# A change to a kernel

A Trainium2 kernel in raw Bass. Each change is traced through the code before it is run; then its result is given, and at the end why.

## The inputs

From the reference program:

~~~python
D_MODEL = 1024
BATCH = 1
SEQ = 1024
DEPTH = 2
A_HEADS = 8
A_HEAD_DIM = 64
A_WIDTH = A_HEADS * A_HEAD_DIM
IDX_HEADS = 8
IDX_DIM = 64
TOPK_MAX = 256
Q_BLOCK = 128
REL_BUCKETS = 32
REL_MAX_DIST = 128
B_HEADS = 4
B_KEY_DIM = 64
B_VAL_DIM = 128
B_KEY_WIDTH = B_HEADS * B_KEY_DIM
B_VAL_WIDTH = B_HEADS * B_VAL_DIM
GATE_RANK = 16
GATE_NORMALIZER = 16.0
GLA_CHUNK = 64
LRU_WIDTH = D_MODEL
LRU_BLOCKS = 4
LRU_BLOCK_DIM = LRU_WIDTH // LRU_BLOCKS
CONV_WIDTH = 4
LRU_C = 8.0
EPS = 1e-6
N_EVEN = (DEPTH + 1) // 2
N_ODD = DEPTH // 2
EVEN_SPLIT_SIZES = (
    A_WIDTH, A_WIDTH, A_WIDTH, A_WIDTH,
    IDX_HEADS * IDX_DIM, IDX_DIM, IDX_HEADS,
    B_KEY_WIDTH, B_KEY_WIDTH, B_VAL_WIDTH,
    B_VAL_WIDTH, GATE_RANK,
)
EVEN_IN = sum(EVEN_SPLIT_SIZES)
MIX_WIDTH_EVEN = A_WIDTH + B_VAL_WIDTH
kernel_name = "hybrid_dsa_gla_rglru_sandwich"
_drawn_inputs = setup_inputs
def setup_inputs(seed: int = 0) -> dict:
    key = jax.random.key(seed)
    ks = jax.random.split(key, 20)
    f32 = jnp.float32
    def nrm(k, shape, scale):
        return jax.random.normal(k, shape, f32) * scale
    u = jax.random.uniform(ks[16], (N_ODD, LRU_WIDTH), f32, 0.9, 0.999)
    a0 = u ** (1.0 / LRU_C)
    return {
        'x': nrm(ks[0], (BATCH, SEQ, D_MODEL), 1.0),
        'rel_bias': nrm(ks[1], (REL_BUCKETS, A_HEADS), 0.2),
        'pre_norm': 1.0 + nrm(ks[2], (DEPTH, D_MODEL), 0.05),
        'post_norm': 1.0 + nrm(ks[3], (DEPTH, D_MODEL), 0.05),
        'even_w_in': nrm(ks[4], (N_EVEN, D_MODEL, EVEN_IN), D_MODEL ** -0.5),
        'even_gate_w2': nrm(ks[5], (N_EVEN, GATE_RANK, B_KEY_WIDTH), GATE_RANK ** -0.5),
        'even_gate_b2': nrm(ks[6], (N_EVEN, B_KEY_WIDTH), 0.1),
        'even_w_out': nrm(ks[7], (N_EVEN, MIX_WIDTH_EVEN, D_MODEL), MIX_WIDTH_EVEN ** -0.5),
        'odd_w_in': nrm(ks[8], (N_ODD, D_MODEL, 2 * LRU_WIDTH), D_MODEL ** -0.5),
        'odd_conv_w': nrm(ks[9], (N_ODD, CONV_WIDTH, LRU_WIDTH), CONV_WIDTH ** -0.5),
        'odd_conv_b': nrm(ks[10], (N_ODD, LRU_WIDTH), 0.02),
        'odd_w_a': nrm(ks[11], (N_ODD, LRU_BLOCKS, LRU_BLOCK_DIM, LRU_BLOCK_DIM), LRU_BLOCK_DIM ** -0.5),
        'odd_b_a': nrm(ks[12], (N_ODD, LRU_WIDTH), 0.02),
        'odd_w_x': nrm(ks[13], (N_ODD, LRU_BLOCKS, LRU_BLOCK_DIM, LRU_BLOCK_DIM), LRU_BLOCK_DIM ** -0.5),
        'odd_b_x': nrm(ks[14], (N_ODD, LRU_WIDTH), 0.02),
        'odd_lambda': jnp.log(a0) - jnp.log1p(-a0),
        'odd_w_out': nrm(ks[15], (N_ODD, LRU_WIDTH, D_MODEL), LRU_WIDTH ** -0.5),
    }
def setup_inputs(seed=0):
    import zlib
    import numpy as np
    out = dict(_drawn_inputs(seed))
    spreads = {}
    factors = {'rel_bias': 3.087, 'odd_b_a': 22.387, 'odd_b_x': 8.0}
    for name, (base, spread) in spreads.items():
        noise = np.random.default_rng([zlib.crc32(name.encode()), seed]).standard_normal(out[name].shape)
        drawn = base * np.exp(spread * noise) if base else spread * noise
        out[name] = __import__('jax').numpy.asarray(drawn.astype(out[name].dtype))
    for name, factor in factors.items():
        out[name] = (out[name] * factor).astype(out[name].dtype)
    return out
~~~

## The kernel

This version passes the check below. Parts that the changes do not touch are left out, as marked.

~~~python
from contextlib import ExitStack, contextmanager
from itertools import zip_longest
import numpy as np
import concourse.bass as bass
from concourse import mybir
F32 = mybir.dt.float32
F32R = mybir.dt.float32r
BF16 = mybir.dt.bfloat16
I32 = mybir.dt.int32
ALU = mybir.AluOpType
ACT = mybir.ActivationFunctionType
P = 128
T = 1024
D = 1024
NT = T // P
KD = D // P
HALF = 512
A_HEADS, A_DIM = 8, 64
PAIRS = A_HEADS // 2
TOPK = 256
B_HEADS, B_KEY, B_VAL = 4, 64, 128
CHUNK = 64
NCH = T // CHUNK
RANK = 16
BUCKETS, MAX_DIST = 32, 128
NEAR = 2 * P
LRU_BLOCKS = 4
EPS = 1e-6
LRU_C = 8.0
NEG = -3.0e38
AQ, AK, AV, AG = 0, 512, 1024, 1536
# ... lines 32 to 37 left out
LOGIT_SCALE = (A_DIM ** -0.5, 1.0)
# ... lines 39 to 42 left out
        self.sem, self.n = sem, 0
    def __call__(self, ins, by=1):
# ... lines 45 to 48 left out
def rounds(eng, count, *per_round):
    bases = [t.n for t, _ in per_round]
    with eng.Fori(0, count) as i:
        for (t, step), base in zip(per_round, bases):
            t.n = base + i * step
        yield i
    for (t, step), base in zip(per_round, bases):
        t.n = base + count * step
def build(nc, x, rel_bias, pre_norm, post_norm, even_w_in, even_gate_w2, gate_b2, even_w_out,
          odd_w_in, odd_channels, odd_w_a, odd_w_x, odd_w_out, near_buckets, out):
    ctx = ExitStack()
    KB = 1024
    BASE = 16512
    R0, R1, R2, R3 = BASE, BASE + 64 * KB, BASE + 128 * KB, BASE + 168 * KB
    R4 = R3 + 39424
    def at(name, shape, dt, offset):
        return nc.alloc_sbuf_tensor_at(name, shape, dt, offset=offset)
    def dram(name, shape):
        return nc.dram_tensor(name, shape, F32).ap()
    def sem(name):
        return ctx.enter_context(nc.semaphore(name))
    hH = at("hH", [P, KD, T], F32R, R0)
    hL = at("hL", [P, KD, T], F32R, R0 + 32 * KB)
    woH = at("woH", [P, KD, D], F32R, R0)
    woL = at("woL", [P, KD, D], F32R, R0 + 32 * KB)
    y = at("y", [P, KD, T], F32, R0)
    xc = at("xc", [P, 2, T], F32, R0 + 32 * KB)
    xcH = at("xcH", [P, 2, T], F32R, R0 + 40 * KB)
    xcL = at("xcL", [P, 2, T], F32R, R0 + 48 * KB)
    raw = at("raw", [P, 2, KD, P], F32, R2)
    raw_row = at("raw_row", [P, 2, D], F32, R2)
    wH = at("wH", [P, 4, KD, P], F32R, R2 + 8 * KB)
    wL = at("wL", [P, 4, KD, P], F32R, R2 + 24 * KB)
# ... lines 82 to 146 left out
    mixT = at("mixT", [P, KD, T], F32, R1 + 16 * KB)
    g_back = at("g_back", [P, NT, B_HEADS * B_VAL], F32, R3)
    gt = at("gt", [P, 2, T], F32, R2 + 16 * KB)
    sg = at("sg", [P, 2, T], F32, R2 + 32 * KB)
    msH = at("msH", [P, 2, KD, P], F32R, R2 + 16 * KB)
    msL = at("msL", [P, 2, KD, P], F32R, R2 + 32 * KB)
    xt1 = at("xt1", [P, 2, D], F32, R3)
    tmp1 = at("tmp1", [P, 2, D], F32, R3 + 8 * KB)
    hn1 = at("hn1", [P, 2, D], F32, R3 + 16 * KB)
    junk2 = at("junk2", [P, D], BF16, R3 + 24 * KB)
    wpre1 = at("wpre1", [P, D], F32, R3 + 26 * KB)
# ... lines 158 to 179 stand in the diff
    ssq, rms, rstd = small[:, 2:10], small[:, 10:18], small[:, 18:26]
    mx, nmx, lsum, rl = small[:, 176:180], small[:, 180:184], small[:, 30:34], small[:, 172:176]
    b2 = small[:, 34:36]
# ... lines 183 to 185 left out
    conv_w = small[:, 68:100].rearrange("p (c j) -> p c j", j=4)
    conv_b, bias_a, bias_x = small[:, 100:108], small[:, 108:116], small[:, 116:124]
    lam, lam_e, lam_p, lam_n = (small[:, 124 + 8 * n:132 + 8 * n] for n in range(4))
    lam_z = small[:, 164:172]
    ps = ctx.enter_context(nc.psum_tensor("ps", [P, 8, HALF], F32))
# ... lines 191 to 196 left out
    def row(a):
        return bass.AP(tensor=a.tensor, offset=a.offset, ap=[[0, P], [1, D]])
    C_BQK, C_BV, C_AG, C_BG, C_AV, C_PAIR, C_WOE, C_ODD, C_WOO = 4, 8, 12, 16, 20, 24, 32, 40, 56
# ... lines 200 to 214 left out
    raw_in = [sem("raw_in0"), sem("raw_in1")]
    mixed_in, mixed_pad, mixed_hi, mixed_lo = sem("mixed_in"), sem("mixed_pad"), sem("mixed_hi"), sem("mixed_lo")
    w_hi, w_lo = sem("w_hi"), sem("w_lo")
# ... lines 218 to 228 left out
        sem(n) for n in ("kn_full", "kn_ready", "att_full", "att_ready", "u_full", "st_ready", "o_full", "o_out", "gla_norm", "gla_scaled"))
    gla_root, upper_used = sem("gla_root"), sem("upper_used")
    gla_out = [sem("gla_out0"), sem("gla_out1")]
    near_in = [sem(f"near_in{i}") for i in range(4)]
    near_ready = sem("near_ready")
    s_full, s_masked, max_ready, exp_done = ([sem(f"{n}{e}") for e in range(2)] for n in ("s_full", "s_masked", "max_ready", "exp_done"))
    turn_full, turn_out, pv_done, out_done = sem("turn_full"), sem("turn_out"), sem("pv_done"), sem("out_done")
    gt_in = [sem("gt_in0"), sem("gt_in1")]
    g_back_in, sig_done, silu_done, mixT_full, mix_done = (sem(n) for n in ("g_back_in", "sig_done", "silu_done", "mixT_full", "mix_done"))
    row_in, units_begun = sem("row_in"), sem("units_begun")
    ms_hi, ms_lo, mix_full, post_rms, post_done, x1_ready = (sem(n) for n in ("ms_hi", "ms_lo", "mix_full", "post_rms", "post_done", "x1_ready"))
    x1_in, x1_out = [sem("x1_in0"), sem("x1_in1")], [sem("x1_out0"), sem("x1_out1")]
    rms1_ready, h1_ready, h1_turned, h1h_done, h1l_done = (sem(n) for n in ("rms1_ready", "h1_ready", "h1_turned", "h1h_done", "h1l_done"))
    par_in, lam_1, lam_3 = sem("par_in"), sem("lam_1"), sem("lam_3")
# ... lines 243 to 253 stand in the diff
    def PAIR_BANK(p, f):
        return (0, 7)[f % 2] if p == 0 else 0
    def keys(qb):
# ... lines 257 to 287 left out
    def _(sp):
        def load_raw(c):
            if c >= 2:
                sp.wait_ge(w_lo, c - 1)
            starts = {0: IQ, C_BQK: BQ, C_BV: BV, C_AG: AG, C_BG: BG, C_AV: AV}
            if c < C_PAIR:
                at_col = starts[c // 4 * 4] + c % 4 * P
                src = w_even[:, :, at_col:at_col + P]
            elif c < C_WOE:
                at_col = (AQ, AK)[c % 2] + (c - C_PAIR) // 2 * P
                src = w_even[:, :, at_col:at_col + P]
            elif c < C_ODD or c >= C_WOO:
                k = c - (C_WOE if c < C_ODD else C_WOO)
                w = even_w_out if c < C_ODD else odd_w_out
# ... lines 302 to 309 stand in the diff
            if t >= 2:
                sp.wait_ge(h_ready, t - 1)
            sp.dma_start(xt0[:, t % 2, :], x[0, t * P:(t + 1) * P, :]).then_inc(x_in[t % 2], 16)
        sp.dma_start(wpre0[:, :], row(pre_norm[0])).then_inc(small_in, 16)
        load_x(0)
        load_x(1)
        load_raw(0)
        load_raw(1)
# ... lines 318 to 363 left out
        for k in range(2, KD):
            load_raw(C_WOE + k)
        load_raw(C_ODD)
        load_raw(C_ODD + 1)
        sp.wait_ge(out_done, NU)
        sp.dma_start(g_back[:, :, :], gla_d.rearrange("(t p) n -> p t n", p=P)).then_inc(g_back_in, 16)
        sp.dma_start(wpost[:, :], row(post_norm[0])).then_inc(row_in, 16)
        for k in range(KD):
# ... lines 372 to 377 stand in the diff
            if t < NT:
                if t >= 2:
                    sp.wait_ge(x1_out[t % 2], 16 * (t // 2))
                    sp.wait_ge(h1_ready, t - 1)
                sp.dma_start(xt1[:, t % 2, :], x[0, t * P:(t + 1) * P, :]).then_inc(x1_in[t % 2], 16)
            if t >= 1 and t - 1 < NT:
                u = t - 1
                sp.wait_ge(x1_ready, u + 1)
                sp.dma_start(x1_d[u * P:(u + 1) * P, :], xt1[:, u % 2, :]).then_inc(x1_out[u % 2], 16)
        for e in range(2):
            sp.wait_ge(x1_out[e], 16 * NT // 2)
        sp.wait_ge(h1_ready, NT)
        def load_gates(n):
# ... lines 391 to 407 stand in the diff
            sp.wait_ge(x2_ready, t + 1)
            sp.dma_start(out[0, t * P:(t + 1) * P, :], tmp2[:, t % 2, :]).then_inc(o2_out[t % 2], 16)
            if t + 2 < NT:
                sp.dma_start(xt2[:, t % 2, :], x1_d[(t + 2) * P:(t + 3) * P, :]).then_inc(x2_in[t % 2], 16)
        for e in range(2):
            sp.wait_ge(o2_out[e], 16 * NT // 2)
    @block.gpsimd
# ... lines 415 to 424 stand in the diff
        pool.memset(ident[:, :], 0.0).then_inc(pool_step, 1)
        pool.memset(epst, EPS).then_inc(const_done, 1)
# ... lines 427 to 432 left out
        for c in range(4):
            low(c)
        pool.wait_ge(mixed_hi, 1)
        pool.tensor_tensor(mxL[:, :, :], rawm[:, :, :], mxH[:, :, :].bitcast(F32), ALU.subtract).then_inc(mixed_lo, 1)
# ... lines 437 to 489 left out
        def near_bias(u):
# ... lines 491 to 497 left out
            dst = mask_of(qb)[:, (qb + 1) * P - w:]
# ... lines 499 to 501 left out
        for a in range(1, STEPS):
# ... lines 503 to 511 left out
            if 25 <= a < 33:
                low(C_WOE + a - 25)
        for k in range(KD):
            pool.wait_ge(sig_done, k + 1)
            pool.tensor_tensor(sg[:, k % 2, :], gt[:, k % 2, :], sg[:, k % 2, :], ALU.mult).then_inc(silu_done, 1)
        low(C_ODD)
        low(C_ODD + 1)
        for t in range(NT):
            pool.wait_ge(ms_hi, t + 1)
            if t >= 2:
# ... lines 522 to 551 stand in the diff
            act.wait_ge(raw_in[c % 2], 16 * (c // 2 + 1))
            if C_WOE <= c < C_ODD or c >= C_WOO:
# ... lines 554 to 562 stand in the diff
            act.activation(wH[:, dst_slot(c), :, :], raw[:, c % 2, :, :], ACT.Copy).then_inc(w_hi, 1)
        steps = Tally(act_step)
        def own(ins):
            steps(ins)
            act.wait_ge(act_step, steps.n)
        def square(t, tile, ss, junk):
            own(act.activation(junk[:, :], tile, ACT.Square, accum_out=ss[:, t:t + 1]))
        def root(t, ss, done):
            act.activation(rms[:, t:t + 1], ss[:, t:t + 1], ACT.Sqrt, bias=epst, scale=1.0 / D).then_inc(done, 1)
# ... lines 572 to 607 left out
        for hf in range(2):
# ... lines 609 to 678 left out
        for t in range(NT + 1):
# ... lines 680 to 684 left out
            if t:
# ... lines 686 to 692 left out
                act.activation(g_st[:, u % 2, :], ps[:, b, :], ACT.Copy)
                for h in range(B_HEADS):
                    ins = act.activation(gjunk[:, h, :], ps[:, b, h * B_VAL:(h + 1) * B_VAL], ACT.Square,
                                         accum_out=gssq[:, u * B_HEADS + h:u * B_HEADS + h + 1])
                ins.then_inc(o_out, 1)
                act.wait_ge(o_out, u + 1)
                four = slice(u * B_HEADS, (u + 1) * B_HEADS)
                act.activation(grms[:, four], gssq[:, four], ACT.Sqrt, bias=epst, scale=1.0 / B_VAL).then_inc(gla_root, 1)
# ... lines 701 to 707 stand in the diff
            if p >= 2:
                act.wait_ge(s_full[1], NT * (p - 1))
            act.activation(qkH[p % 2][:, j, hf * HALF:(hf + 1) * HALF], ps[:, PAIR_BANK(p, f), :], ACT.Copy,
                           scale=LOGIT_SCALE[j]).then_inc(proj_high, 1)
        def high_pair(c):
            act.wait_ge(raw_in[c % 2], 16 * (c // 2 + 1))
            act.wait_ge(proj_full, Q_PAIR + 4 * ((c - C_PAIR) // 2 - 1) + 3 + c % 2)
            act.activation(wH[:, c % 2, :, :], raw[:, c % 2, :, :], ACT.Copy).then_inc(w_hi, 1)
# ... lines 716 to 763 left out
        for t in range(NT + 1):
            if t < NT:
                b = S_BANK[t % 2]
                act.wait_ge(mix_full, t + 1)
                own(act.activation(junk2[:, :].rearrange("p (b w) -> p b w", b=2), ps[:, b:b + 2, :], ACT.Square, accum_out=ssq[:, t:t + 1]))
                root(t, ssq, post_rms)
                if t + 2 < NT:
                    split_mix(t + 2)
                act.wait_ge(x1_ready, t + 1)
                square(t, xt1[:, t % 2, :], ssq, junk2)
                root(t, ssq, rms1_ready)
            if t:
                u = t - 1
                act.wait_ge(h1_turned, u + 1)
# ... lines 778 to 891 stand in the diff
                dve.wait_ge(rms_ready, t + 1)
                own(dve.reciprocal(rstd[:, t:t + 1], rms[:, t:t + 1]))
                if t >= 2:
                    dve.wait_ge(h_turned, t - 1)
                dve.scalar_tensor_tensor(hn0[:, t % 2, :], xt0[:, t % 2, :], rstd[:, t:t + 1], wpre0[:, :],
                                         ALU.mult, ALU.mult).then_inc(h_ready, 1)
            if t:
                u = t - 1
                dve.wait_ge(hh_done, u + 1)
                b = S_BANK[u % 2]
                toks = slice(u * P, (u + 1) * P)
                dve.tensor_tensor(hL[:, :, toks], ps[:, b:b + 2, :].rearrange("p b (k n) -> p (b k) n", n=P),
                                  hH[:, :, toks].bitcast(F32), ALU.subtract).then_inc(hl_done, 1)
        for c in range(4):
            for hf in range(2):
                cols = slice(hf * HALF, (hf + 1) * HALF)
                dve.wait_ge(proj_high, 2 * c + hf + 1)
                dve.tensor_tensor(iqL[:, c, cols], ps[:, hf, :], iqH[:, c, cols].bitcast(F32), ALU.subtract).then_inc(proj_free, 1)
        for hf in range(2):
            cols = slice(hf * HALF, (hf + 1) * HALF)
# ... lines 912 to 935 left out
        def count(qb, threshold, op, dst, upper=False):
# ... lines 937 to 959 left out
        for first, end, upper in ((0, BITS - 1 - 16, True), (BITS - 1 - 16, BITS - 1, False)):
# ... lines 961 to 984 left out
        for hf in range(2):
# ... lines 986 to 1085 left out
        for hf in range(2):
# ... lines 1087 to 1103 left out
        for k in range(KD):
            dve.wait_ge(mixT_full, k + 1)
            dve.wait_ge(silu_done, k + 1)
            b = S_BANK[k % 2]
# ... lines 1108 to 1128 stand in the diff
                    dve.wait_ge(h1_turned, t - 1)
                dve.scalar_tensor_tensor(hn1[:, t % 2, :], xt1[:, t % 2, :], rstd[:, t:t + 1], wpre1[:, :],
                                         ALU.mult, ALU.mult).then_inc(h1_ready, 1)
            if t:
                u = t - 1
                dve.wait_ge(h1h_done, u + 1)
                toks = slice(u * P, (u + 1) * P)
                for i in range(2):
# ... lines 1137 to 1191 stand in the diff
        def own(ins):
            steps(ins)
            pe.wait_ge(pe_step, steps.n)
        def three(dst, lhs, rhs, k, nk):
            (lH, lL), (rH, rL) = lhs, rhs
            pe.matmul(dst, lH, rH, start=k == 0, stop=False)
            pe.matmul(dst, lH, rL, start=False, stop=False)
            return pe.matmul(dst, lL, rH, start=False, stop=k == nk - 1)
        def weights_first(bank, weights, hf, xs=(lambda k: hH[:, k, :], lambda k: hL[:, k, :]), ks=range(KD)):
            cols = slice(hf * HALF, (hf + 1) * HALF)
            for k in ks:
                last = three(ps[:, bank, :], [w[:, k, :] for w in weights], [h(k)[:, cols] for h in xs], k, KD)
            return last
        def column_chunk(c, s, q, parity):
            pe.wait_ge(w_lo, c + 1)
# ... lines 1207 to 1213 stand in the diff
        def turn_h(t, src, first_bank, full):
            for k in range(KD):
                last = pe.transpose(ps[:, first_bank + k // 4, k % 4 * P:(k % 4 + 1) * P], src[:, t % 2, k * P:(k + 1) * P], ident[:, :])
            last.then_inc(full, 1)
        for t in range(NT):
# ... lines 1219 to 1221 left out
            turn_h(t, hn0, S_BANK[t % 2], h_turned)
        for c in range(4):
            pe.wait_ge(w_lo, c + 1)
# ... lines 1225 to 1231 left out
        for hf in range(2):
# ... lines 1233 to 1235 left out
        for t in range(NT):
            last = pe.matmul(ps[:, 0, t * A_HEADS:(t + 1) * A_HEADS], iwblr[0:A_HEADS, t * P:(t + 1) * P],
# ... lines 1238 to 1417 left out
        def out_tile(t, s, mh, ml, woh, wol, lo_done, freed, full):
            pe.wait_ge(lo_done, t + 1)
            if freed is not None:
                pe.wait_ge(freed, t - 1)
            for hf in range(2):
                cols = slice(hf * HALF, (hf + 1) * HALF)
                for k in range(KD):
                    last = three(ps[:, S_BANK[s] + hf, :], (mh[:, s, k, :], ml[:, s, k, :]), (woh[:, k, cols], wol[:, k, cols]), k, KD)
            last.then_inc(full, 1)
        def turn_h1(t, s):
            pe.wait_ge(h1_ready, t + 1)
            if not (isinstance(t, int) and t == 0):
                pe.wait_ge(h1l_done, t)
            for k in range(KD):
                last = pe.transpose(ps[:, 6 + k // 4, k % 4 * P:(k % 4 + 1) * P], hn1[:, s, k * P:(k + 1) * P], ident[:, :])
            last.then_inc(h1_turned, 1)
        even = (msH, msL, woH, woL, ms_lo)
        out_tile(0, 0, *even, None, mix_full)
        out_tile(1, 1, *even, None, mix_full)
        turn_h1(0, 0)
        with rounds(pe, (NT - 2) // 2) as i:
# ... lines 1439 to 1465 stand in the diff
                            last = three(ps[:, S_BANK[g] + hf, :],
# ... lines 1467 to 1479 stand in the diff
def laid_out(inputs):
    arrays = {name: np.ascontiguousarray(inputs[name]) for name in _WHOLE}
# ... lines 1482 to 1515 left out
~~~

## The check

Each version is built for the chip and then run in the instruction-level simulator with its race detector on. The run must end, and the outputs must be finite and agree with the reference within bounds. A version can fail by a data race, a semaphore race, a deadlock, NaN or inf, wrong values, a read of memory that it has not written, or a refusal by the build. The simulator fills memory that was never written with NaN and refuses most reads of bytes that still belong to an earlier tile. The race detector takes semaphore waits and drains, with what follows from them, as order. Queue order serves between TensorE's matmuls and transposes, except in the row-tile case below; on another engine it does not order a compute instruction's write after an earlier compute instruction's read, whatever the distance. It also counts as data races, when nothing orders them, two engines on one PSUM bank and 32-partition quadrant, reads included; two matmuls from different row tiles of one tiling mode into one bank and quadrant; and two Pool instructions in which different Q7 cores both read or both write the same 16 partitions, the cores being counted from each operand's start partition. A wait on an engine's compute instruction covers its earlier compute instructions. Most reads of SBUF or PSUM bytes last written under another tensor's name are refused, padding included.

## Change 1, to the kernel above

~~~diff
--- before.py
+++ after.py
@@ -158,22 +158,27 @@
     wpost = at("wpost", [P, D], F32, R3 + 33280)
     h1H = at("h1H", [P, KD, T], F32R, R1 + 16 * KB)
     h1L = [at("h1L0", [P, KD // 2, T], F32R, R1), at("h1L1", [P, KD // 2, T], F32R, R1 + 48 * KB)]
-    gw_raw = at("gw_raw", [P, 2, 2, 2 * P], F32, R3)
-    gwH = at("gwH", [P, 2, 2, 2 * P], F32R, R3 + 4 * KB)
-    gwL = at("gwL", [P, 2, 2, 2 * P], F32R, R3 + 8 * KB)
-    t_r = at("t_r", [P, T], F32, R3 + 12 * KB)
-    t_i = at("t_i", [P, T], F32, R3 + 16 * KB)
-    t_a = at("t_a", [P, T], F32, R3 + 20 * KB)
-    t_t = at("t_t", [P, T], F32, R3 + 24 * KB)
+    w_slot_H = [at(f"w_slot_H{i}", [P, KD, P], F32R, R2 + off * KB) for i, off in enumerate((8, 12, 16))]
+    w_slot_L = [at(f"w_slot_L{i}", [P, KD, P], F32R, R2 + off * KB) for i, off in enumerate((24, 28, 20))]
+    xr = at("xr", [P, 2, T + 4], F32, R2 + 32 * KB)
+    gw_raw = at("gw_raw", [P, 2, 2, 2 * P], F32, R3 + 1 * KB)
+    gwH = at("gwH", [P, 2, 2, 2 * P], F32R, R3 + 5 * KB)
+    gwL = at("gwL", [P, 2, 2, 2 * P], F32R, R3 + 9 * KB)
+    t_r = at("t_r", [P, 2, T], F32, R3 + 13 * KB)
+    t_i = at("t_i", [P, 2, T], F32, R3 + 21 * KB)
+    t_a = at("t_a", [P, 2, T], F32, R3 + 29 * KB)
     silu_g = at("silu_g", [P, 2, T], F32, R0 + 56 * KB)
-    xr = at("xr", [P, T + 4], F32, R3 + 28 * KB)
-    w2oH = at("w2oH", [P, KD, D], F32R, R1)
-    w2oL = at("w2oL", [P, KD, D], F32R, R1 + 32 * KB)
-    ysH = at("ysH", [P, 2, KD, P], F32R, R2 + 16 * KB)
-    ysL = at("ysL", [P, 2, KD, P], F32R, R2 + 32 * KB)
-    xt2 = at("xt2", [P, 2, D], F32, R3)
-    tmp2 = at("tmp2", [P, 2, D], F32, R3 + 8 * KB)
-    junk3 = at("junk3", [P, D], BF16, R3 + 16 * KB)
+    ys_at = [R2 + 32 * KB, R2 + 36 * KB] + [R0 + (40 + 4 * i) * KB for i in range(4)] + [R0 + 32 * KB, R0 + 36 * KB]
+    ysH = [at(f"ysH{k}", [P, T], F32R, ys_at[k]) for k in range(KD)]
+    ysL = [at(f"ysL{k}", [P, T], F32R, R0 + 4 * k * KB) for k in range(KD)]
+    w2_at = [(R3 + 5 * KB, R3 + 9 * KB), (R2 + 12 * KB, R2 + 28 * KB), (R2 + 16 * KB, R2 + 20 * KB)]
+    w2_at += [(R1 + 8 * i * KB, R1 + (8 * i + 4) * KB) for i in range(KD - 3)]
+    w2oH = [at(f"w2oH{k}", [P, D], F32R, w2_at[k][0]) for k in range(KD)]
+    w2oL = [at(f"w2oL{k}", [P, D], F32R, w2_at[k][1]) for k in range(KD)]
+    wpost2 = at("wpost2", [P, D], F32, R3 + 1 * KB)
+    xt2 = at("xt2", [P, 2, D], F32, R0 + 56 * KB)
+    tmp2 = at("tmp2", [P, 2, D], F32, R3 + 21 * KB)
+    junk3 = at("junk3", [P, D], BF16, R3 + 29 * KB)
     ident = at("ident", [P, P], F32, R4)
     small = at("small", [P, 200], F32, R4 + 512)
     epst, onet = small[:, 0:1], small[:, 1:2]
@@ -243,11 +248,22 @@
     gw_in, gw_hi, gw_lo, gw_used = sem("gw_in"), sem("gw_hi"), sem("gw_lo"), sem("gw_used")
     xr_ready, conv_done, xch_done, xcl_done = sem("xr_ready"), sem("conv_done"), sem("xch_done"), sem("xcl_done")
     odd_full, xr_pad, sgg_done, silu_g_done = sem("odd_full"), sem("xr_pad"), sem("sgg_done"), sem("silu_g_done")
+    input_gated = sem("input_gated")
     gate_full, gate_sig, decay_done, tanh_done, ratio_done, mult_done, y_done = (
         sem(n) for n in ("gate_full", "gate_sig", "decay_done", "tanh_done", "ratio_done", "mult_done", "y_done"))
     x2_in, o2_out = [sem("x2_in0"), sem("x2_in1")], [sem("o2_out0"), sem("o2_out1")]
     ys_hi, ys_lo, mix2_full, post2_rms, post2_done, x2_ready = (sem(n) for n in ("ys_hi", "ys_lo", "mix2_full", "post2_rms", "post2_done", "x2_ready"))
     dve_step, act_step, pool_step, pe_step = sem("dve_step"), sem("act_step"), sem("pool_step"), sem("pe_step")
+    ODD_SEQ = [(0, 0), (0, 1), (1, 0), (1, 1), (0, 2), (0, 3), (2, 0), (2, 1),
+               (1, 2), (1, 3), (3, 0), (3, 1), (2, 2), (2, 3), (3, 2), (3, 3)]
+    ODD_HALVES = [(0, 0), (1, 0), (0, 1), (1, 1)] + [(i, hf) for i in range(2, len(ODD_SEQ)) for hf in range(2)]
+    ODD_BANK = [0, 1, 6, 7]
+    W2_BANK = [2, 4, 0, 6]
+    def odd_half(n, m, hf):
+        return ODD_HALVES.index((ODD_SEQ.index((n, m)), hf))
+    def evictions(i):
+        conv = sum(ODD_SEQ[c][1] < 2 for c, hf in ODD_HALVES[:i + 1])
+        return conv, i + 1 - conv
     S_BANK = [2, 4]
     IX_BANK = [2, 4, 6]
     TURN_BANK = [1, 6]
@@ -302,8 +318,8 @@
                 sp.dma_start(raw_row[:, c % 2, :], w[0, k * P:(k + 1) * P, :]).then_inc(raw_in[c % 2], 16)
                 return
             else:
-                n, j = divmod(c - C_ODD, 4)
-                at_col = j // 2 * D + (2 * n + j % 2) * P
+                n, m = ODD_SEQ[c - C_ODD]
+                at_col = m // 2 * D + (2 * n + m % 2) * P
                 src = w_odd[:, :, at_col:at_col + P]
             sp.dma_start(raw[:, c % 2, :, :], src).then_inc(raw_in[c % 2], 16)
         def load_x(t):
@@ -372,6 +388,8 @@
             if k >= 2:
                 sp.wait_ge(silu_done, k - 1)
             sp.dma_start(gt[:, k % 2, :], gate_d[k]).then_inc(gt_in[k % 2], 16)
+        load_raw(C_ODD + 2)
+        load_raw(C_ODD + 3)
         sp.wait_ge(mix_done, KD)
         sp.dma_start(wpre1[:, :], row(pre_norm[1])).then_inc(row_in, 16)
         for t in range(NT + 2):
@@ -391,17 +409,18 @@
             for g, w in enumerate((odd_w_a, odd_w_x)):
                 sp.dma_start(gw_raw[:, g, :, :], w[0, n].rearrange("(k p) e -> p k e", p=P)).then_inc(gw_in, 16)
         load_gates(0)
-        for n in range(LRU_BLOCKS):
-            for j in range(4):
-                c = C_ODD + 4 * n + j + 2
-                load_raw(c)
-            if n + 1 < LRU_BLOCKS:
-                sp.wait_ge(gw_lo, n + 1)
-                load_gates(n + 1)
+        for i in range(4, len(ODD_SEQ)):
+            if i in (5, 9, 13):
+                sp.wait_ge(gw_lo, i // 4)
+                load_gates(i // 4)
+            load_raw(C_ODD + i)
+        load_raw(C_WOO)
+        load_raw(C_WOO + 1)
+        sp.wait_ge(gw_lo, LRU_BLOCKS)
+        sp.dma_start(wpost2[:, :], row(post_norm[1])).then_inc(row_in, 16)
         for k in range(2, KD):
             load_raw(C_WOO + k)
-        sp.wait_ge(y_done, KD + 2)
-        sp.dma_start(wpost[:, :], row(post_norm[1])).then_inc(row_in, 16)
+        sp.wait_ge(y_done, KD)
         for t in range(2):
             sp.dma_start(xt2[:, t % 2, :], x1_d[t * P:(t + 1) * P, :]).then_inc(x2_in[t % 2], 16)
         for t in range(NT):
@@ -415,10 +434,15 @@
     def _(pool):
         def low(c):
             pool.wait_ge(w_hi, c + 1)
-            if C_WOE <= c < C_ODD or c >= C_WOO:
-                k = c - (C_WOE if c < C_ODD else C_WOO)
-                hi, lo = (woH, woL) if c < C_ODD else (w2oH, w2oL)
-                pool.tensor_tensor(lo[:, k, :], raw_row[:, c % 2, :], hi[:, k, :].bitcast(F32), ALU.subtract).then_inc(w_lo, 1)
+            if C_WOE <= c < C_ODD:
+                k = c - C_WOE
+                pool.tensor_tensor(woL[:, k, :], raw_row[:, c % 2, :], woH[:, k, :].bitcast(F32), ALU.subtract).then_inc(w_lo, 1)
+            elif c >= C_WOO:
+                k = c - C_WOO
+                pool.tensor_tensor(w2oL[k][:, :], raw_row[:, c % 2, :], w2oH[k][:, :].bitcast(F32), ALU.subtract).then_inc(w_lo, 1)
+            elif c >= C_ODD:
+                s = (c - C_ODD) % 3
+                pool.tensor_tensor(w_slot_L[s][:, :, :], raw[:, c % 2, :, :], w_slot_H[s][:, :, :].bitcast(F32), ALU.subtract).then_inc(w_lo, 1)
             else:
                 s = dst_slot(c)
                 pool.tensor_tensor(wL[:, s, :, :], raw[:, c % 2, :, :], wH[:, s, :, :].bitcast(F32), ALU.subtract).then_inc(w_lo, 1)
@@ -522,30 +546,17 @@
                 pool.wait_ge(mix_full, t - 1)
             pool.tensor_tensor(msL[:, t % 2, :, :], mixT[:, :, t * P:(t + 1) * P], msH[:, t % 2, :, :].bitcast(F32),
                                ALU.subtract).then_inc(ms_lo, 1)
-        def low_odd(c, s):
-            pool.wait_ge(w_hi, c + 1)
-            pool.tensor_tensor(wL[:, s, :, :], raw[:, s % 2, :, :], wH[:, s, :, :].bitcast(F32), ALU.subtract).then_inc(w_lo, 1)
         def low_gates(n):
             pool.wait_ge(gw_hi, n + 1)
             pool.tensor_tensor(gwL[:, :, :, :], gw_raw[:, :, :, :], gwH[:, :, :, :].bitcast(F32), ALU.subtract).then_inc(gw_lo, 1)
-        def odd_weights(n, last):
-            low_odd(C_ODD + 4 * n + 2, 2)
-            low_odd(C_ODD + 4 * n + 3, 3)
-            low_gates(n)
-            if not last:
-                low_odd(C_ODD + 4 * n + 4, 0)
-                low_odd(C_ODD + 4 * n + 5, 1)
-        with rounds(pool, LRU_BLOCKS - 1) as n:
-            odd_weights(n, False)
-        odd_weights(LRU_BLOCKS - 1, True)
+        for i in range(2, len(ODD_SEQ)):
+            if i == 3:
+                low_gates(0)
+            if i in (7, 11, 15):
+                low_gates(i // 4)
+            low(C_ODD + i)
         for k in range(KD):
             low(C_WOO + k)
-        for t in range(NT):
-            pool.wait_ge(ys_hi, t + 1)
-            if t >= 2:
-                pool.wait_ge(mix2_full, t - 1)
-            pool.tensor_tensor(ysL[:, t % 2, :, :], y[:, :, t * P:(t + 1) * P], ysH[:, t % 2, :, :].bitcast(F32),
-                               ALU.subtract).then_inc(ys_lo, 1)
     @block.scalar
     def _(act):
         def high(c):
@@ -554,9 +565,20 @@
                 k = c - (C_WOE if c < C_ODD else C_WOO)
                 if c < C_ODD:
                     act.wait_ge(proj_full, Q_PAIR + 4 * PAIRS)
+                    act.activation(woH[:, k, :], raw_row[:, c % 2, :], ACT.Copy).then_inc(w_hi, 1)
                 else:
-                    act.wait_ge(odd_full, 5 + 8 * LRU_BLOCKS)
-                act.activation((woH if c < C_ODD else w2oH)[:, k, :], raw_row[:, c % 2, :], ACT.Copy).then_inc(w_hi, 1)
+                    act.wait_ge(gate_full, 4 * LRU_BLOCKS)
+                    if k >= 2:
+                        act.wait_ge(odd_full, len(ODD_HALVES) - (2 if k == 2 else 0))
+                    act.activation(w2oH[k][:, :], raw_row[:, c % 2, :], ACT.Copy).then_inc(w_hi, 1)
+                return
+            if c >= C_ODD:
+                i = c - C_ODD
+                if i == 2:
+                    act.wait_ge(mix_full, NT)
+                if i >= 3:
+                    act.wait_ge(odd_full, ODD_HALVES.index((i - 3, 1)) + 1)
+                act.activation(w_slot_H[i % 3][:, :, :], raw[:, c % 2, :, :], ACT.Copy).then_inc(w_hi, 1)
                 return
             if 4 <= c < C_PAIR + 2:
                 act.wait_ge(proj_full, used_up(c - (4 if c < C_AV + 2 else 2)))
@@ -701,7 +723,6 @@
         act.wait_ge(par_in, 16)
         own(act.activation(lam_e, lam, ACT.Abs))
         act.activation(lam_e, lam_e, ACT.Exp, scale=-1.0).then_inc(lam_1, 1)
-        act.sem_inc(gate_sig, 1)
         def split_pair(p, f):
             hf, j = divmod(f, 2)
             act.wait_ge(proj_full, Q_PAIR + 4 * p + f + 1)
@@ -778,114 +799,113 @@
                 act.activation(h1H[:, :, u * P:(u + 1) * P], ps[:, 6:8, :].rearrange("p b (k n) -> p (b k) n", n=P),
                                ACT.Copy).then_inc(h1h_done, 1)
         act.wait_ge(xr_pad, 1)
-        def high_odd(c, s, n):
-            act.wait_ge(odd_full, 3 + 2 * (c - C_ODD - 2))
-            act.activation(wH[:, s, :, :], raw[:, s % 2, :, :], ACT.Copy).then_inc(w_hi, 1)
-        def gates_of(n, j):
-            J = 2 * n + j
-            act.wait_ge(y_done, J + 2)
-            for g, dst, bias in ((0, t_r, bias_a), (1, t_i, bias_x)):
-                act.wait_ge(gate_full, 1 + 4 * n + 2 * j + g + 1)
-                b = S_BANK[g]
-                act.activation(dst[:, :].rearrange("p (b w) -> p b w", b=2), ps[:, b:b + 2, :], ACT.Sigmoid,
-                               bias=bias[:, bass.ds(J, 1)]).then_inc(gate_sig, 1)
-            act.wait_ge(gate_sig, 1 + 4 * n + 2 * j + 1)
-            act.activation(t_a[:, :], t_r[:, :], ACT.Exp, scale=lam_n[:, bass.ds(J, 1)]).then_inc(decay_done, 1)
-            act.activation(t_t[:, :], t_r[:, :], ACT.Tanh, scale=lam_p[:, bass.ds(J, 1)]).then_inc(tanh_done, 1)
-        def root_of(n, j):
-            act.wait_ge(ratio_done, 2 * n + j + 1)
-            act.activation(t_r[:, :], t_t[:, :], ACT.Sqrt).then_inc(mult_done, 1)
-        def xr_of(n, j):
-            for hf in range(2):
-                act.wait_ge(odd_full, 5 + 8 * n + 2 * j + hf + 1)
-                act.wait_ge(conv_done, 1 + 2 * n + j)
-                act.activation(xr[:, 3 + hf * HALF:3 + (hf + 1) * HALF], ps[:, hf, :], ACT.Copy).then_inc(xr_ready, 1)
+        def xr_of(n, j, hf):
+            i = odd_half(n, j, hf)
+            act.wait_ge(odd_full, i + 1)
+            if n and hf == 0:
+                act.wait_ge(conv_done, 2 * (n - 1) + j + 1)
+            act.activation(xr[:, j, 3 + hf * HALF:3 + (hf + 1) * HALF], ps[:, ODD_BANK[i % 4], :], ACT.Copy).then_inc(xr_ready, 1)
         def xch_of(n, j):
-            act.wait_ge(gate_full, 1 + 4 * n)
-            act.wait_ge(conv_done, 1 + 2 * n + j + 1)
+            if n:
+                act.wait_ge(gate_full, 4 * n)
+            act.wait_ge(conv_done, 2 * n + j + 1)
             act.activation(xcH[:, j, :], xc[:, j, :], ACT.Copy).then_inc(xch_done, 1)
-        def second_weights(n):
-            for m in (2, 3):
-                act.wait_ge(raw_in[m % 2], 16 * (2 * n + C_ODD // 2 + 2))
-                high_odd(C_ODD + 4 * n + m, m, n)
         def gate_weights(n):
             act.wait_ge(gw_in, 32 * n + 32)
-            act.wait_ge(gate_full, 1 + 4 * n)
+            if n:
+                act.wait_ge(gate_full, 4 * n)
             act.activation(gwH[:, :, :, :], gw_raw[:, :, :, :], ACT.Copy).then_inc(gw_hi, 1)
-        def next_weights(n, j):
-            act.wait_ge(raw_in[j], 16 * (2 * n + C_ODD // 2 + 3))
-            high_odd(C_ODD + 4 * n + 4 + j, j, n)
         def silu_of(n, j):
-            act.wait_ge(y_done, 2 * n + j + 1)
+            if n:
+                act.wait_ge(y_done, 2 * (n - 1) + j + 1)
             for hf in range(2):
-                act.wait_ge(odd_full, 5 + 8 * n + 4 + 2 * j + hf + 1)
-                act.activation(silu_g[:, j, hf * HALF:(hf + 1) * HALF], ps[:, hf, :], ACT.Sigmoid).then_inc(sgg_done, 1)
-        def ahead(n, next_weights):
-            second_weights(n + 1)
-            gates_of(n, 0)
-            xr_of(n + 1, 0)
-            root_of(n, 0)
-            gates_of(n, 1)
-            xch_of(n + 1, 0)
-            xr_of(n + 1, 1)
-            root_of(n, 1)
-            gate_weights(n + 1)
-            xch_of(n + 1, 1)
+                i = odd_half(n, 2 + j, hf)
+                act.wait_ge(odd_full, i + 1)
+                act.activation(silu_g[:, j, hf * HALF:(hf + 1) * HALF], ps[:, ODD_BANK[i % 4], :], ACT.Sigmoid).then_inc(sgg_done, 1)
+        def sigmoids(n):
+            if n:
+                act.wait_ge(y_done, 2 * n)
             for j in range(2):
-                if next_weights:
-                    next_weights(n + 1, j)
-                silu_of(n + 1, j)
+                for g, dst, bias in ((0, t_r, bias_a), (1, t_i, bias_x)):
+                    act.wait_ge(gate_full, 4 * n + 2 * j + g + 1)
+                    b = S_BANK[g]
+                    act.activation(dst[:, j, :].rearrange("p (b w) -> p b w", b=2), ps[:, b:b + 2, :], ACT.Sigmoid,
+                                   bias=bias[:, 2 * n + j:2 * n + j + 1]).then_inc(gate_sig, 1)
+        def decays(n):
+            act.wait_ge(gate_sig, 4 * n + 4)
+            for j in range(2):
+                J = 2 * n + j
+                act.activation(t_a[:, j, :], t_r[:, j, :], ACT.Exp, scale=lam_n[:, J:J + 1])
+                act.activation(y[:, J, :], t_r[:, j, :], ACT.Tanh, scale=lam_p[:, J:J + 1]).then_inc(tanh_done, 1)
+        def roots(n):
+            for j in range(2):
+                act.wait_ge(ratio_done, 2 * n + j + 1)
+                act.activation(t_r[:, j, :], y[:, 2 * n + j, :], ACT.Sqrt).then_inc(mult_done, 1)
+        def split_y(k):
+            if k < 2:
+                act.wait_ge(conv_done, 2 * LRU_BLOCKS)
+            elif k >= 6:
+                act.wait_ge(input_gated, 2 * LRU_BLOCKS)
+            act.wait_ge(y_done, k + 1)
+            act.activation(ysH[k][:, :], y[:, k, :], ACT.Copy).then_inc(ys_hi, 1)
         act.wait_ge(lam_3, 1)
-        second_weights(0)
-        xr_of(0, 0)
+        high(C_ODD + 2)
+        for j in range(2):
+            xr_of(0, j, 0)
         gate_weights(0)
-        xch_of(0, 0)
-        xr_of(0, 1)
-        xch_of(0, 1)
-        next_weights(0, 0)
-        silu_of(0, 0)
-        next_weights(0, 1)
-        silu_of(0, 1)
-        for_weights = LRU_BLOCKS - 2
-        with rounds(act, for_weights) as n:
-            ahead(n, next_weights)
-        ahead(for_weights, None)
+        for j in range(2):
+            xr_of(0, j, 1)
+            high(C_ODD + 3 + j)
+        for j in range(2):
+            xch_of(0, j)
+        for n in range(LRU_BLOCKS):
+            if n + 1 < LRU_BLOCKS:
+                for j in range(2):
+                    for hf in range(2):
+                        xr_of(n + 1, j, hf)
+                    high(C_ODD + ODD_SEQ.index((n + 1, j)) + 3)
+            sigmoids(n)
+            if n + 1 < LRU_BLOCKS:
+                gate_weights(n + 1)
+            decays(n)
+            if n + 1 < LRU_BLOCKS:
+                silu_of(n, 0)
+                high(C_ODD + ODD_SEQ.index((n, 2)) + 3)
+                for j in range(2):
+                    xch_of(n + 1, j)
+                roots(n)
+                silu_of(n, 1)
+                if n + 2 < LRU_BLOCKS:
+                    high(C_ODD + ODD_SEQ.index((n, 3)) + 3)
         n = LRU_BLOCKS - 1
         for k in range(2):
             high(C_WOO + k)
-        gates_of(n, 0)
+            split_y(k)
+        split_y(2)
+        silu_of(n, 0)
+        split_y(3)
+        roots(n)
         high(C_WOO + 2)
-        root_of(n, 0)
+        split_y(4)
+        split_y(5)
+        silu_of(n, 1)
         high(C_WOO + 3)
-        gates_of(n, 1)
+        split_y(6)
         high(C_WOO + 4)
-        high(C_WOO + 5)
-        root_of(n, 1)
-        high(C_WOO + 6)
-        high(C_WOO + 7)
-        act.wait_ge(y_done, KD + 2)
-        def split_y(t):
-            if t >= 2:
-                act.wait_ge(mix2_full, t - 1)
-            act.activation(ysH[:, t % 2, :, :], y[:, :, t * P:(t + 1) * P], ACT.Copy).then_inc(ys_hi, 1)
-        split_y(0)
-        split_y(1)
+        split_y(7)
+        for k in range(5, KD):
+            high(C_WOO + k)
         for t in range(NT):
-            b = S_BANK[t % 2]
+            b = W2_BANK[t % 4]
             act.wait_ge(mix2_full, t + 1)
             own(act.activation(junk3[:, :].rearrange("p (b w) -> p b w", b=2), ps[:, b:b + 2, :], ACT.Square, accum_out=ssq[:, t:t + 1]))
             root(t, ssq, post2_rms)
-            if t + 2 < NT:
-                split_y(t + 2)
     @block.vector
     def _(dve):
         steps = Tally(dve_step)
         def own(ins):
             steps(ins)
             dve.wait_ge(dve_step, steps.n)
-        dve.sem_inc(conv_done, 1)
-        dve.sem_inc(silu_g_done, 2)
-        dve.sem_inc(y_done, 2)
         dve.wait_ge(small_in, 16)
         for t in range(NT + 1):
             if t < NT:
@@ -1108,21 +1128,20 @@
             dve.tensor_tensor(mixT[:, k, :].rearrange("p (b w) -> p b w", b=2), ps[:, b:b + 2, :],
                               sg[:, k % 2, :].rearrange("p (b w) -> p b w", b=2), ALU.mult).then_inc(mix_done, 1)
         dve.wait_ge(row_in, 32)
-        def after(t, full_rms, xt, tmp, x_in_sems, posts, xs, wait_out=None):
-            b = S_BANK[t % 2]
+        def after(t, b, weight, full_rms, xt, tmp, x_in_sems, posts, xs, wait_out=None):
             dve.wait_ge(full_rms, t + 1)
             own(dve.reciprocal(rstd[:, t:t + 1], rms[:, t:t + 1]))
             if wait_out is not None:
                 wait_out()
             dve.scalar_tensor_tensor(tmp[:, t % 2, :].rearrange("p (b w) -> p b w", b=2), ps[:, b:b + 2, :], rstd[:, t:t + 1],
-                                     wpost[:, :].rearrange("p (b w) -> p b w", b=2), ALU.mult, ALU.mult).then_inc(posts, 1)
+                                     weight[:, :].rearrange("p (b w) -> p b w", b=2), ALU.mult, ALU.mult).then_inc(posts, 1)
             dve.wait_ge(posts, t + 1)
             dve.wait_ge(x_in_sems[t % 2], 16 * (t // 2 + 1))
             dst = xt if wait_out is None else tmp
             dve.tensor_tensor(dst[:, t % 2, :], xt[:, t % 2, :], tmp[:, t % 2, :], ALU.add).then_inc(xs, 1)
         for t in range(NT + 1):
             if t < NT:
-                after(t, post_rms, xt1, tmp1, x1_in, post_done, x1_ready)
+                after(t, S_BANK[t % 2], wpost, post_rms, xt1, tmp1, x1_in, post_done, x1_ready)
                 dve.wait_ge(rms1_ready, t + 1)
                 own(dve.reciprocal(rstd[:, t:t + 1], rms[:, t:t + 1]))
                 if t >= 2:
@@ -1137,55 +1156,94 @@
                     ins = dve.tensor_tensor(h1L[i][:, :, toks], ps[:, 6 + i, :].rearrange("p (k n) -> p k n", n=P),
                                             h1H[:, 4 * i:4 * i + 4, toks].bitcast(F32), ALU.subtract)
                 ins.then_inc(h1l_done, 1)
-        dve.memset(xr[:, 0:3], 0.0).then_inc(xr_pad, 1)
         dve.wait_ge(mix_full, NT)
+        dve.memset(xr[:, :, 0:3], 0.0).then_inc(xr_pad, 1)
         def convolve(n, j):
-            J = bass.ds(2 * n + j, 1)
-            dve.wait_ge(xr_ready, 4 * n + 2 * j + 2)
-            own(dve.tensor_scalar(xc[:, j, :], xr[:, 0:T], conv_w[:, J, 0], conv_b[:, J], ALU.mult, ALU.add))
+            J = 2 * n + j
+            if n:
+                dve.wait_ge(input_gated, 2 * (n - 1) + j + 1)
+            dve.wait_ge(xr_pad, 1)
+            dve.wait_ge(xr_ready, evictions(odd_half(n, j, 1))[0])
+            own(dve.tensor_scalar(xc[:, j, :], xr[:, j, 0:T], conv_w[:, J:J + 1, 0], conv_b[:, J:J + 1], ALU.mult, ALU.add))
             for i in range(1, 4):
-                ins = dve.scalar_tensor_tensor(xc[:, j, :], xr[:, i:i + T], conv_w[:, J, i], xc[:, j, :], ALU.mult, ALU.add)
+                ins = dve.scalar_tensor_tensor(xc[:, j, :], xr[:, j, i:i + T], conv_w[:, J:J + 1, i], xc[:, j, :], ALU.mult, ALU.add)
                 if i < 3:
                     own(ins)
                 else:
                     ins.then_inc(conv_done, 1)
-        def split_and_silu(n):
-            for j in range(2):
-                dve.wait_ge(xch_done, 2 * n + j + 1)
-                dve.tensor_tensor(xcL[:, j, :], xc[:, j, :], xcH[:, j, :].bitcast(F32), ALU.subtract).then_inc(xcl_done, 1)
-            for j in range(2):
-                for hf in range(2):
-                    cols = slice(hf * HALF, (hf + 1) * HALF)
-                    dve.wait_ge(sgg_done, 4 * n + 2 * j + hf + 1)
-                    dve.tensor_tensor(silu_g[:, j, cols], ps[:, hf, :], silu_g[:, j, cols], ALU.mult).then_inc(silu_g_done, 1)
+        def low_conv(n, j):
+            dve.wait_ge(xch_done, 2 * n + j + 1)
+            dve.tensor_tensor(xcL[:, j, :], xc[:, j, :], xcH[:, j, :].bitcast(F32), ALU.subtract).then_inc(xcl_done, 1)
+        def gate_input(n, j):
+            dve.wait_ge(gate_sig, 4 * n + 2 * j + 2)
+            dve.tensor_tensor(t_i[:, j, :], t_i[:, j, :], xc[:, j, :], ALU.mult).then_inc(input_gated, 1)
+        def ratio(n, j):
+            dve.wait_ge(tanh_done, 2 * n + j + 1)
+            own(dve.tensor_tensor(t_r[:, j, :], t_a[:, j, :], t_a[:, j, :], ALU.mult))
+            dve.scalar_tensor_tensor(y[:, 2 * n + j, :], t_r[:, j, :], 1.0, y[:, 2 * n + j, :], ALU.add, ALU.mult).then_inc(ratio_done, 1)
+        def silu_half(n, j, hf):
+            i = odd_half(n, 2 + j, hf)
+            cols = slice(hf * HALF, (hf + 1) * HALF)
+            dve.wait_ge(sgg_done, evictions(i)[1])
+            dve.tensor_tensor(silu_g[:, j, cols], ps[:, ODD_BANK[i % 4], :], silu_g[:, j, cols], ALU.mult).then_inc(silu_g_done, 1)
         def recur(n, j):
-            dve.wait_ge(tanh_done, 2 * n + j + 1)
-            own(dve.tensor_tensor(t_r[:, :], t_a[:, :], t_a[:, :], ALU.mult))
-            dve.scalar_tensor_tensor(t_t[:, :], t_r[:, :], 1.0, t_t[:, :], ALU.add, ALU.mult).then_inc(ratio_done, 1)
-            dve.wait_ge(gate_sig, 1 + 4 * n + 2 * j + 2)
-            own(dve.tensor_tensor(t_i[:, :], t_i[:, :], xc[:, j, :], ALU.mult))
             dve.wait_ge(mult_done, 2 * n + j + 1)
-            own(dve.tensor_tensor(t_i[:, :], t_i[:, :], t_r[:, :], ALU.mult))
-            dve.wait_ge(decay_done, 2 * n + j + 1)
-            yt = y[:, bass.ds(2 * n + j, 1), :].rearrange("p a n -> p (a n)")
-            own(dve.tensor_tensor_scan(yt, t_a[:, :], t_i[:, :], 0.0, ALU.mult, ALU.add))
-            dve.tensor_tensor(yt, yt, silu_g[:, j, :], ALU.mult).then_inc(y_done, 1)
+            dve.wait_ge(input_gated, 2 * n + j + 1)
+            own(dve.tensor_tensor(t_i[:, j, :], t_i[:, j, :], t_r[:, j, :], ALU.mult))
+            own(dve.tensor_tensor_scan(y[:, 2 * n + j, :], t_a[:, j, :], t_i[:, j, :], 0.0, ALU.mult, ALU.add))
+        def gated(n, j):
+            dve.wait_ge(silu_g_done, 4 * n + 2 * j + 2)
+            dve.tensor_tensor(y[:, 2 * n + j, :], y[:, 2 * n + j, :], silu_g[:, j, :], ALU.mult).then_inc(y_done, 1)
+        def low_y(k):
+            dve.wait_ge(ys_hi, k + 1)
+            dve.tensor_tensor(ysL[k][:, :], y[:, k, :], ysH[k][:, :].bitcast(F32), ALU.subtract).then_inc(ys_lo, 1)
         for j in range(2):
             convolve(0, j)
-        split_and_silu(0)
-        with rounds(dve, LRU_BLOCKS - 1, (steps, 2 * 3 + 2 * 4)) as n:
+        for j in range(2):
+            low_conv(0, j)
+        for n in range(LRU_BLOCKS - 1):
+            for j in range(2):
+                gate_input(n, j)
+                convolve(n + 1, j)
+            for j in range(2):
+                ratio(n, j)
+            for hf in range(2):
+                silu_half(n, 0, hf)
+            dve.wait_ge(gate_full, 4 * n + 4)
+            for j in range(2):
+                low_conv(n + 1, j)
             for j in range(2):
                 recur(n, j)
-                convolve(n + 1, j)
-            split_and_silu(n + 1)
+            gated(n, 0)
+            for hf in range(2):
+                silu_half(n, 1, hf)
+            gated(n, 1)
+        n = LRU_BLOCKS - 1
         for j in range(2):
-            recur(LRU_BLOCKS - 1, j)
+            gate_input(n, j)
+        for j in range(2):
+            ratio(n, j)
+        for k in range(3):
+            low_y(k)
+        for hf in range(2):
+            silu_half(n, 0, hf)
+        low_y(3)
+        recur(n, 0)
+        gated(n, 0)
+        recur(n, 1)
+        for k in (4, 5):
+            low_y(k)
+        for hf in range(2):
+            silu_half(n, 1, hf)
+        gated(n, 1)
+        for k in (6, 7):
+            low_y(k)
         dve.wait_ge(row_in, 48)
         for t in range(NT):
             def stored():
                 if t >= 2:
                     dve.wait_ge(o2_out[t % 2], 16 * (t // 2))
-            after(t, post2_rms, xt2, tmp2, x2_in, post2_done, x2_ready, stored)
+            after(t, W2_BANK[t % 4], wpost2, post2_rms, xt2, tmp2, x2_in, post2_done, x2_ready, stored)
     @block.tensor
     def _(pe):
         steps = Tally(pe_step)
@@ -1207,7 +1265,6 @@
             for hf in range(2):
                 pe.wait_ge(proj_free, q + hf - 1)
                 weights_first((parity + hf) % 2, (wH[:, s], wL[:, s]), hf).then_inc(proj_full, 1)
-        pe.sem_inc(gate_full, 1)
         pe.wait_ge(w2_in, 48)
         pe.matmul(ps[0:A_HEADS, 7, 0:3 * P], reltab[:, :], nbt[:, :], start=True, stop=True).then_inc(bias_sum, 1)
         pe.wait_ge(const_done, 3)
@@ -1439,27 +1496,25 @@
             for s in range(2):
                 out_tile(2 * i + s + 2, s, *even, post_done, mix_full)
                 turn_h1(2 * i + s + 1, 1 - s)
-        turn_h1(NT - 1, 1)
-        pe.sem_inc(odd_full, 5)
-        pe.wait_ge(post_done, NT)
-        pe.wait_ge(h1l_done, NT)
-        with rounds(pe, LRU_BLOCKS) as n:
-            for m in range(4):
-                pe.wait_ge(w_lo, C_ODD + 4 * n + m + 1)
-                for hf in range(2):
-                    if m in (1, 2):
-                        pe.wait_ge(xr_ready, 4 * n + 2 * m - 2 + hf + 1)
-                    else:
-                        pe.wait_ge(silu_g_done, 4 * n + (1 if m == 0 else 3) + hf)
-                    weights_first(hf, (wH[:, m], wL[:, m]), hf, xs=(lambda k: h1H[:, k, :], lambda k: h1L[k // 4][:, k % 4, :])).then_inc(odd_full, 1)
+        def odd_chunk(i):
+            c, hf = ODD_HALVES[i]
+            if hf == 0:
+                pe.wait_ge(w_lo, C_ODD + c + 1)
+            if i >= 4:
+                conv, gates = evictions(i - 4)
+                if ODD_SEQ[ODD_HALVES[i - 4][0]][1] < 2:
+                    pe.wait_ge(xr_ready, conv)
+                else:
+                    pe.wait_ge(silu_g_done, gates)
+            weights_first(ODD_BANK[i % 4], (w_slot_H[c % 3], w_slot_L[c % 3]), hf,
+                          xs=(lambda k: h1H[:, k, :], lambda k: h1L[k // 4][:, k % 4, :])).then_inc(odd_full, 1)
+        def block_gates(n):
             pe.wait_ge(xcl_done, 2 * n + 2)
             pe.wait_ge(gw_lo, n + 1)
             for j in range(2):
                 for g in range(2):
-                    if j == 1:
-                        pe.wait_ge(gate_sig, 1 + 4 * n + g + 1)
-                    else:
-                        pe.wait_ge(gate_sig, 1 + 4 * n)
+                    if 4 * n + 2 * j >= 2:
+                        pe.wait_ge(gate_sig, 4 * n + 2 * j + g - 1)
                     for hf in range(2):
                         cols = slice(hf * HALF, (hf + 1) * HALF)
                         for k in range(2):
@@ -1467,13 +1522,40 @@
                                          (gwH[:, g, k, j * P:(j + 1) * P], gwL[:, g, k, j * P:(j + 1) * P]),
                                          (xcH[:, k, cols], xcL[:, k, cols]), k, 2)
                     last.then_inc(gate_full, 1)
-        pe.wait_ge(w_lo, C_WOO + KD)
-        odd = (ysH, ysL, w2oH, w2oL, ys_lo)
-        out_tile(0, 0, *odd, None, mix2_full)
-        out_tile(1, 1, *odd, None, mix2_full)
-        with rounds(pe, (NT - 2) // 2) as i:
-            for s in range(2):
-                out_tile(2 * i + s + 2, s, *odd, post2_done, mix2_full)
+        odd_chunk(0)
+        odd_chunk(1)
+        turn_h1(NT - 1, 1)
+        pe.wait_ge(post_done, NT)
+        pe.wait_ge(h1h_done, NT)
+        pe.wait_ge(h1l_done, NT)
+        for i in range(2, 8):
+            odd_chunk(i)
+        for n in range(LRU_BLOCKS):
+            block_gates(n)
+            first = odd_half(n, 2, 0)
+            for i in range(first, first + (8 if n + 2 < LRU_BLOCKS else 4)):
+                odd_chunk(i)
+        def final_part(t, k):
+            toks = slice(t * P, (t + 1) * P)
+            for hf in range(2):
+                cols = slice(hf * HALF, (hf + 1) * HALF)
+                last = three(ps[:, W2_BANK[t % 4] + hf, :], (ysH[k][:, toks], ysL[k][:, toks]), (w2oH[k][:, cols], w2oL[k][:, cols]), k, KD)
+            return last
+        pe.wait_ge(gate_sig, 4 * LRU_BLOCKS)
+        for k in range(KD):
+            pe.wait_ge(w_lo, C_WOO + k + 1)
+            pe.wait_ge(ys_lo, k + 1)
+            for t in range(4):
+                if k == 0 and t >= 2:
+                    pe.wait_ge(silu_g_done, 4 * LRU_BLOCKS - 2 * (3 - t))
+                last = final_part(t, k)
+                if k == KD - 1:
+                    last.then_inc(mix2_full, 1)
+        for t in range(4, NT):
+            pe.wait_ge(post2_done, t - 3)
+            for k in range(KD):
+                last = final_part(t, k)
+            last.then_inc(mix2_full, 1)
     ctx.close()
 _WHOLE = ["x", "rel_bias", "pre_norm", "post_norm", "even_w_in", "even_gate_w2", "even_w_out", "odd_w_in",
           "odd_w_a", "odd_w_x", "odd_w_out"]
~~~

### Trace

1. Hunks in order.
- Allocations: `w_slot_H/L`, two-slot `xr`, `gw_raw`/`gwH`/`gwL` moved by 1 KB, doubled `t_r`/`t_i`/`t_a`, per-row `ysH`/`ysL`/`w2oH`/`w2oL`, `wpost2`, `xt2`, `tmp2`, `junk3`.
- Tables: `input_gated`, `ODD_SEQ`, `ODD_HALVES`, `ODD_BANK`, `W2_BANK`, `evictions`.
- Sync: new column order, earlier loads 42 and 43, gate loads at i = 5, 9, 13, `wpost2`.
- Pool: `low` per slot, gates at i = 3, 7, 11, 15, no y split.
- ACT: static LRU schedule, `split_y` per channel row.
- DVE: `input_gated`, `ratio`, `silu_half`, `low_y`, parameters for `after`.
- PE: `odd_chunk`, `block_gates`, four output tiles interleaved over k.

2. Does `xr` fit? It takes 2·1028·4 = 8224 B from R2+32 KB, while R3 is R2+40 KB, so 32 B spill onto `xt1`. Only the (j=1, hf=1) write reaches them. ACT runs `gate_weights(0)` first, whose `gw_in` DMAs follow both `x1_out` waits and `h1_ready` NT. Hence the last `xt1` store has landed. `gw_raw` starts at R3+1 KB, clear of the spill. `t_a` ends at R3+37 KB, below R4 at 38.5 KB.

3. Slot 2 (R2+16 and R2+20 KB) covers `msH`, and `xr` covers `msL`. `if i == 2: act.wait_ge(mix_full, NT)` precedes both ACT writes, Pool follows through `w_hi`, and the DVE memset follows its own `mix_full` wait. PE had waited `ms_lo`, so Pool's reads are covered too.

4. PE runs `odd_chunk(0)` and `odd_chunk(1)` before `turn_h1(NT-1, 1)`. They are (0,0) and (1,0): columns 0..511, tokens of tiles 0..3, banks 0 and 1. The preceding `turn_h1(6)` waited `h1l_done` 6, so the data exists. Chunk 2 goes to bank 6, after `h1h_done` and `h1l_done` reach NT. Earlier users of banks 0/1 are in left-out lines, but the mix stage consumes their results.

5. Weight reuse: `high` for i ≥ 3 waits the second half of chunk i-3. i=3 waits odd_full 3, i=4 waits 4, i=5 waits 6, i=15 waits chunk 12's half 25, value 26. ACT calls run 42, 43, 44, then 45, 46, 47, 48 in n=0, 49..52 in n=1, 53..55 in n=2. No chunk is missed or repeated, and Pool takes the same order.

6. Do gate loads close a cycle? Sync at i=5 waits `gw_lo` 1; Pool gives it after low(42), from `gate_weights(0)`, before high(43). At i=9, gw_lo 2 needs `gate_weights(1)` in n=0, and load 49 is first needed in n=1. At i=13, gw_lo 3 comes from n=1 and load 53 is needed in n=2. Pool's gates before low(47), low(51), low(55) match ACT's order. The early loads 42 and 43 need w_lo 41 and 42, which Pool issues before the ms loop, so they need no x1 load.

7. PSUM rotation: half 4 waits xr_ready 1, half 7 waits 4, and xr increments come in halves 0, 1, 2, 3. Half 8 reuses bank 0 after xr_ready 5. Half 12 waits `silu_g_done` 1, half 14 waits 3, half 16 waits xr_ready 9, half 28 waits silu_g_done 9, half 31 waits 12. DVE increments in that order, and each DVE read follows ACT's sigmoid through `sgg_done`.

8. Gate banks: n=0, j=1 waits gate_sig 1+g; n=1, j=0 waits 3+g. Each is the previous sigmoid from that bank pair. Removing the sem_inc offsets is matched: sigmoids wait gate_full 4n+2j+g+1. First-use banks 2..5 are covered by `post_done` NT.

9. Middle trip n=0 to 1 for deadlock: ACT `xr_of(1, …)` needs conv_done 1, 2. DVE `convolve(1, j)` needs input_gated, hence sigmoids(0), and PE block_gates(0) has xcl_done 2. ACT then gives tanh, silu (0,2), xch 3 and 4, roots; DVE takes ratio, silu, low_conv, recur, gated in compatible order. `silu_half(0,1)` needs odd_full 12, and halves 10/11 depend on xr 7/8. PE halves 12..15 then need silu_g_done 1..4, all available. No cycle appears.

10. SBUF reuse in the recurrence: `xc` is rewritten after `input_gated`, after DVE waited `xch_done`. `xcH` and `xcL` wait gate_full for the preceding block. `t_r` written in `ratio` follows `tanh_done`, which also covers the earlier exponential. `roots` overwrites `t_r` after `ratio_done`; the scan writes `y` after `mult_done`. `t_i`, `t_r`, `t_a` are next rewritten by ACT after y_done 2n. `silu_g` waits y_done 2(n-1)+j+1.

11. Final buffers: `ysH0/1` use xr bytes after conv_done 8; `ysH2..5` use xcH/xcL after gate_full 16 (from high(56)); `ysH6/7` use xc after input_gated 8. `ysL[k]` lies exactly on `y[k]`: an element-for-element in-place subtract after `ys_hi`, and no later read uses the name `y`. `xt2` lies on silu_g and waits y_done 8.

12. Output weights: w0 on gwH/gwL after gate_full 16. w1 on slot 1, last chunk 13, halves 26/27, which PE issues before block_gates(3), so gate_full 16 covers it; the Trainium skill states matmuls complete in program order. w2 on slot 2, chunk 14, waits odd_full 30. w3..7 on h1L0/h1H wait 32. `wpost2` waits gw_lo 4, and its total of 48 on `row_in` matches DVE.

13. Tail on ACT and DVE: low_y(0..2) follows split_y(0..2). silu (3,2) precedes split_y(3) and low_y(3). Roots precede recur(3,·). high(58) needs halves 28/29, which need silu_g_done 9/10. split_y(4,5) precede silu_of(3,1), and DVE takes low_y(4,5) before that silu. split_y(6) and split_y(7) need y_done 7 and 8, given before low_y(6).

14. PE tail: tiles 0/1 on banks 2..5 after gate_sig 16. Tile 2 on banks 0/1 waits silu_g_done 14 (halves 28/29), tile 3 on 6/7 waits 16. Could interleaved starts clear sums? The Trainium skill's PSUM page says a first matmul clears flags over its bank and quadrants; each open group here has its own bank. Tiles 4..7 wait post2_done 1..4, matching bank reuse.

15. `junk3` overwrites t_a after mix2_full, which follows ys_lo 8 and so the scans. `tmp2` overwrites t_i after scans closed by `own`; later slots wait `o2_out`. All operands are SBUF, or a single PSUM input on ACT/DVE, and Pool touches SBUF only.

16. No fault was found. The riskiest access is xr's 32-byte spill onto `xt1`, closed by `act.wait_ge(gw_in, 32 * n + 32)` before the hf=1 eviction. Next is ysL over y, closed by `dve.wait_ge(ys_hi, k + 1)`. The forecast is a pass, with residual doubt over left-out lines.

Verdict before the run: it passes the check (chance of passing: 85 in 100).

### Result

The version passed the check. It also gave the right result on a Trainium2 chip.

## Why change 1 passed

A near version failed with a data race:

~~~text
PsumBankConflict: PSUM bank conflict (core 0): Activation READ(ps) and the earlier PE WRITE(ps) both use PSUM bank 0, partitions 0-31, and nothing orders them: the earlier instruction is PE instruction #4821 and engine Activation is only synchronized with PE instructions through #4797.
Prior Instruction I-9491 :  PE Matmult out=[dt.float32@ps_set:[[4096, 128], [1, 512]]] in=[dt.float32r@h1H_131_set+7168:[[8192, 128], [1, 512]], dt.float32r@w_slot_L2_139_set+896:[[1024, 128], [1, 128]]] start_tensor_calc=False stop_tensor_calc=True tile_size=(128, 128) tile_position=(0, 0)  update:S[odd_full]++1
[cut]
~~~

From that version to this one:

~~~diff
--- before.py
+++ after.py
@@ -1534,5 +1534,5 @@
             block_gates(n)
             first = odd_half(n, 2, 0)
-            for i in range(first, min(first + 8, len(ODD_HALVES))):
+            for i in range(first, first + (8 if n + 2 < LRU_BLOCKS else 4)):
                 odd_chunk(i)
         def final_part(t, k):
~~~

The easiest place to break is the PE schedule in the `block_gates` loop. `odd_full` is a running count, so each of the 32 entries of `ODD_HALVES` must be issued once and in order. PE issues 0 to 7 first, then 8 to 15, 16 to 23, 24 to 27 and 28 to 31. The bound `(8 if n + 2 < LRU_BLOCKS else 4)` gives exactly that.

The near version's `min(first + 8, len(ODD_HALVES))` issued 24 to 31 at n=2 and 28 to 31 again at n=3, 36 in all. `silu_of(3, 0)` waits `odd_full` 29, which the first issue of half 28 already meets. ACT also has `gate_full` 16 from `sigmoids(3)`, likely the synchronization through #4797. The repeated half has 8·3 = 24 matmuls, so it ends at #4821. It writes bank 0 from `w_slot_L2` (chunk 14, 14 % 3 = 2), as the message prints, with `update:S[odd_full]++1`. Its own wait, `silu_g_done` 9, was already met. The ACT read is not named further; it is likely that sigmoid. The bank rule is in the message and in the skill's PSUM page; the count comes from the code.

The trace in hindsight. The forecast was right. Steps 7, 12 and 14 carry facts that the pass needs but that the near version shares: bank reuse per half, halves 26/27 before `block_gates(3)`, and tile 2 waiting `silu_g_done` 14. Step 5's "No chunk is missed or repeated" counts ACT's weight splits, 42 to 55, and holds. The same count was never made for PE's halves, where the near version broke, so that risk was closed only implicitly. Step 4 leaves earlier users of banks 0/1 to left-out lines; the pass settles that doubt for the checker, and the chip run gave the right result.

To carry over. When a loop that issues work in groups is reordered or runs ahead, list the indices each trip issues and check that every one appears exactly once: the first issue already satisfies the waits meant for that index, so those waits do not order the repeat's write against the reads behind them.
